# Hybrid layer: gated linear attention, RWKV-style recurrence, output projection and feed-forward

A Trainium2 kernel in raw Bass, and a series of changes to it. Each change is traced through the code, then its result is given.

The kernel keeps all its working data in one SBUF arena of 53,200 fp32 columns and eight PSUM banks, and every engine runs its own program, ordered against the others by semaphores. A norm and `GH` attention heads come first, then `NP` = 8 channel pairs, then the output projection and the feed-forward block. In the pair loop each trip has 48 slots, in which the 16 chunk steps of pair i - 1 (`chunk_side`) are interleaved with the projections of pair i (`first_phase`); `second_phase` then prepares the chunk matrices of pair i. The tensor engine fills banks and raises `done`, and the scalar and vector engines empty them and raise `out_of`. On the vector engine `st` adds one to `v_step` and waits for it, with 29 such steps per trip.

## The inputs

The reference program's inputs, by name, type and shape:

~~~text
x_prompt: float32 [1, 1024, 1024]
x_sample: float32 [8, 1, 1024]
state_shift: float32 [1, 8, 1024]
state_wkv: float32 [1, 8, 16, 64, 64]
state_gla: float32 [1, 8, 4, 128, 256]
norm_mix: float32 [1, 1024]
w_in: float32 [1, 1024, 7312]
mu_shift: float32 [1, 3200]
rwkv_w0: float32 [1, 1024]
rwkv_w2: float32 [1, 64, 1024]
rwkv_a0: float32 [1, 1024]
rwkv_a2: float32 [1, 64, 1024]
rwkv_k_k: float32 [1, 1024]
rwkv_k_a: float32 [1, 1024]
rwkv_r_k: float32 [1, 16, 64]
rwkv_lnx_g: float32 [1, 1024]
rwkv_lnx_b: float32 [1, 1024]
vres_w1: float32 [0, 1024, 32]
vres_mu: float32 [0, 32]
vres_w2: float32 [0, 32, 1024]
vres_v0: float32 [0, 1024]
gla_a2: float32 [1, 16, 512]
gla_ab: float32 [1, 512]
gla_norm_g: float32 [1, 256]
w_o: float32 [1, 1024, 1024]
norm_ffn: float32 [1, 1024]
ffn_w_gu: float32 [1, 1024, 5632]
ffn_w_down: float32 [1, 2816, 1024]
norm_final: float32 [1024]
~~~

## The kernel

This version passes the check below. Parts that the changes do not touch are left out, as marked.

~~~python
from contextlib import ExitStack
import concourse.bass as bass
from concourse import mybir
F32 = mybir.dt.float32
F32R = mybir.dt.float32r
I32 = mybir.dt.int32
ACT = mybir.ActivationFunctionType
ALU = mybir.AluOpType
AX_X = mybir.AxisListType.X
P = 128
D = 1024
KT = D // P
T = 1024
NS = 8
TS = T + NS
XC = T + 2 * NS
HD = 64
NP = D // P
CR = 64
NC = T // CR
GH = 4
DK = 128
DV = 256
VT = DV // P
CG = 128
NG = T // CG
F = 2816
FT = F // P
NORM_EPS = 1e-6
GN_EPS = 64e-5
GLA_EPS = 1e-5
GATE_NORM = 16.0
HALF_DECAY = 0.5 * float(2.718281828459045) ** -0.5
XB = [(0, 348), (348, 346), (694, 346)]
XT = [(0, 348), (348, 346), (694, 338)]
TB = [(0, 344), (344, 344), (688, 344)]
PB = [(0, 342), (342, 342), (684, 340)]
LEVELS = [2, 4, 8, 16, 32]
C_ONES, C_BONES, C_ID, C_IDS, C_NIDS = 0, 128, 256, 384, 448
C_MG, C_MK, C_ML, C_M2, C_M2T, C_OFF = 512, 640, 768, 832, 896, 960
C_MGB = C_OFF + 64 * len(LEVELS)
C_OFFB = C_MGB + 128
C_RR = C_OFFB + 128 * len(LEVELS)
C_RG = C_RR + T
C_CAUSAL = C_RG + T
C_DELTA = C_CAUSAL + 128
C_EPS = C_DELTA + NS
NCONST = C_EPS + 3
(P_MUR, P_MUK, P_MUV, P_W0, P_A0, P_KK, P_KA, P_RK, P_LNG, P_LNB) = range(10)
P_CMUR, P_CMUK, P_CMUV, P_HW0, P_HA0, P_CKA = range(10, 16)
NPAR = 16
W_R, W_K, W_V, W_G = 0, 1024, 2048, 3072
W_LORA = 4096
WP = 4224
G_Q, G_K, G_V, G_B = 0, 1024, 2048, 4096
WG = 6144
def hybrid_step(nc, xT, prevT, gains, consts, w_lo, w_glo, mu_lo, w_gla, w_gla2, glapar, w_pair, par,
                gla_s, wkv_s, w_o, w_gu, w_d, yT, shT, wkvp, glap, wkvs, glas):
    with ExitStack() as ctx:
        def rounded(name, off, n):
            with ExitStack() as below:
                if off:
                    below.enter_context(nc.sbuf_tensor(name + "_below", [P, off], F32))
                return below.enter_context(nc.sbuf_tensor(name, [P, n], F32R))
        A0 = 24832 + NCONST + 3 * KT
        A0 += -A0 % 8
        WOUT, WFFN = A0 + 8264, 24832 + C_BONES
        MGHR = [rounded(f"merged_high{kt}", kt * TS, TS) for kt in range(KT)]
        MGLR = [rounded(f"merged_low{kt}", 8320 + kt * TS, TS) for kt in range(KT)]
        WOHR = [rounded(f"wo_high{j}", WOUT + 1024 * j, D) for j in range(2)]
        WOLR = [rounded(f"wo_low{j}", WOUT + 2048 + 1024 * j, D) for j in range(2)]
        XHR = MGHR
        XLR = [rounded(f"x_low{kt}", 8256 + kt * TS, TS) for kt in range(KT)]
        WGHR = [rounded(f"gate_up_high{q}", WFFN + 2048 * q, D) for q in range(2)]
        WGLR = [rounded(f"gate_up_low{q}", WFFN + 2048 * q + 1024, D) for q in range(2)]
        arena = ctx.enter_context(nc.sbuf_tensor("arena", [P, 53200], F32))
        bank = [ctx.enter_context(nc.psum_tensor(f"bank{n}", [P, 512], F32)) for n in range(8)]
        def sem(name):
            return ctx.enter_context(nc.semaphore(name))
        def at(off, *dims):
            n = 1
            for d in dims:
                n *= d
            assert off + n <= 53200
            v = arena[:, off:off + n]
            if len(dims) == 1:
                return v
            names = "abcd"[:len(dims)]
            return v.rearrange("p (" + " ".join(names) + ") -> p " + " ".join(names),
                               **{names[j]: dims[j] for j in range(1, len(dims))})
        XN = at(0, KT, XC)
        MG = at(8320, KT, TS)
        WB = at(16576, WG)
        PAR = at(22720, NP, NPAR)
        MULO = at(22880, 2)
        GPAR = at(22882, GH + VT)
        CUR = at(22890, 24)
        GCUR = at(22914, 1)
        LO = at(22920, XC)
        SMALL = 23960
        CON = at(24832, NCONST)
        ONES = CON[:, C_ONES:C_ONES + 128]
        BONES = CON[:, C_BONES:C_BONES + 128]
        IDF = CON[:, C_ID:C_ID + 128]
        IDS = CON[:, C_IDS:C_IDS + 64]
        NIDS = CON[:, C_NIDS:C_NIDS + 64]
        GAINS = at(24832 + NCONST, 3, KT)
        EPS = [CON[:, C_EPS + j:C_EPS + j + 1] for j in range(3)]
        N_SQ = [at(A0 + 1032 * j, TS) for j in range(2)]
        N_RS = at(A0 + 2064, TS)
        N_WLO = at(A0 + 3096, KT, 128)
        N_T0 = at(A0 + 4120, 1 + XC)
        N_WGLO = at(A0 + 5168, KT, 16)
        o = A0
        def take(n):
            nonlocal o
            s = o
            o += n + (-n % 8)
            return s
        GLO = at(take(XC), XC)
        E0 = at(take(TS), TS)
        LA = at(take(TS), TS)
        GB = at(take(T), T)
        EPG = at(take(T), T)
        EMG = at(take(T), T)
        GK_ = at(take(TS), TS)
        GQ_ = at(take(TS), TS)
        TGB = at(take(2 * TS), VT, TS)
        VTM = at(take(9 * DV), 9, DV)
        ATT = at(take(T), NG, CG)
        KTM = at(take(T), NG, CG)
        OG = at(take(2 * TS), VT, TS)
        SP = [at(take(DV), DV) for _ in range(2)]
        SF = at(take(DV), DV)
        GSQ = at(take(2 * TS), VT, TS)
        GS0 = at(take(NS * DV), NS, DV)
        VEXP = at(take(NS * DV), NS, DV)
        GKS = at(take(128), 128)
        GA2 = at(take(128), 128)
        GDM = at(take(NG), NG)
        GDE = at(take(NG), NG)
        GF = at(take(NG), NG)
        GAS = at(take(NS), NS)
# ... lines 144 to 147 left out
        X_ = at(t0ofs, NC, CR)
        kofs = take(TS)
        K = at(kofs, TS)
        R = at(take(TS), TS)
        V = at(take(TS), TS)
        aofs = take(TS)
        A = at(aofs, TS)
        BE = at(aofs, T)
        PPB = [at(aofs + 1024 * j, 8, 2 * CR) for j in range(2)]
        KE = at(take(T), T)
        ldofs = take(TS)
        LD = at(ldofs, TS)
        B = at(ldofs, T)
        PP = at(ldofs, NC, CR)
        KP = at(take(TS), TS)
        KP_END = o
        EM = at(take(TS), TS)
        epofs = take(NC * 65)
        EP = at(epofs, NC, 65)
        GTB = [at(epofs, 8, 2 * CR), at(16576 + WP, 8, 2 * CR)]
        RK = at(take(TS), TS)
        TG = at(take(TS), TS)
        O = at(take(T), T)
        AR = at(take(2 * T), NC, 2, CR)
        GT = at(take(T), NC, CR)
        AK = at(take(2 * T), NC, 2, CR)
        Y = at(take(T), NC, CR)
        YB = [at(take(T), 8, 2 * CR), CON[:, C_RG:C_RG + T].rearrange("p (a b) -> p a b", b=2 * CR)]
        VTT = at(take(T), NC, CR)
        KTT = at(take(T), NC, CR)
        BTT = at(take(T), NC, CR)
        SS = [at(take(HD), HD) for _ in range(2)]
        SD = at(take(HD), HD)
        RH = at(take(HD), HD)
        U = at(take(HD), HD)
        DC = at(take(NC), NC)
        LNP = at(take(2), 2)
        pair_end = o
        assert max(gla_end, pair_end) <= 53200, (gla_end, pair_end)
        Q_R, Q_KP, Q_V, Q_KK, Q_KA, Q_W = range(6)
        SV = at(SMALL, 6, NP, NS)
        SB = at(SMALL + 384, NP, NS)
        STG = at(SMALL + 448, NP, NS)
        SO = at(SMALL + 512, NP, NS)
        SM_END = SMALL + 576
# ... lines 193 to 197 left out
        QQ = at(s_, 6, HD)
        SA = at(s_ + 384, HD)
        OO = at(s_ + 448, HD)
        ST = at(s_ + 512, 8)
        O2 = at(s_ + 520, 2 * HD)
        OSQ = at(s_ + 648, HD)
        assert s_ + 712 <= 22720 and KP_END >= A0 + 8192
        MGH = at(0, KT, TS)
        assert KP_END == WOUT
        f_ = WOUT
        WOH = [at(f_ + 1024 * j, KT, 128) for j in range(2)]
        WOL = [at(f_ + 2048 + 1024 * j, KT, 128) for j in range(2)]
        F_SQ = [at(A0 + TS * kt, TS) for kt in range(KT)]
        F_RS = at(f_ + 4096, TS)
        XH = at(0, KT, TS)
        XL = at(8256, KT, TS)
        H = at(16576, KT, TS)
        w_ = WFFN
        WGH = [at(w_ + 2048 * j, KT, 128) for j in range(2)]
        WGL = [at(w_ + 2048 * j + 1024, KT, 128) for j in range(2)]
        assert C_BONES + 4096 <= C_EPS and C_ONES + 128 <= C_BONES
        f0 = A0
        ACTV = at(f0, FT, TS)
        assert f0 + FT * TS <= 53200, f0
        KH = FT // 2
        WD0 = [at(w_ + 2048 * j, KH, 128) for j in range(2)]
        WD = [at(8320 + 4096, FT, 128), at(8320, FT, 128)]
        Y_SQ = [at(TS * kt, TS) for kt in range(KT)]
        Y_RS = at(WFFN, TS)
# ... lines 227 to 299 left out
        osq_ready = sem("sample_root_ready")
        mg_ready = sem("merged_ready")
        h_loaded = sem("h_loaded")
        wo_loaded = [sem(f"wo_loaded{j}") for j in range(2)]
        mg_hi, mg_lo = sem("merged_high_ready"), sem("merged_low_ready")
        wo_hi, wo_lo = sem("wo_high_ready"), sem("wo_low_ready")
        sq2, sq3 = sem("ffn_square_ready"), sem("final_square_ready")
        xn2_ready, x_hi, x_lo = sem("ffn_input_ready"), sem("ffn_input_high_ready"), sem("ffn_input_low_ready")
        gu_loaded = [sem(f"gate_up_loaded{j}") for j in range(2)]
        gu_hi, gu_lo = sem("gate_up_high_ready"), sem("gate_up_low_ready")
        wd0_loaded = [sem(f"first_down_loaded{j}") for j in range(2)]
        wd_loaded = [sem(f"down_loaded{j}") for j in range(2)]
        yn_ready = sem("y_ready")
        stored, shift_stored = sem("stored"), sem("shift_stored")
        J_NORM, J_LO, J_GLO = 1, 2, 3
        J_GLA, PER_GLA = 3, 6
        J_PAIR, PER_PAIR = J_GLA + GH * PER_GLA, 10
        J_WO = J_PAIR + NP * PER_PAIR
        J_N2 = J_WO + KT + 1
        J_FFN = J_N2
        J_DOWN = J_FFN + 2 * FT
        J_N3 = J_DOWN + KT + 1
        SLOTS = 3 * NC
        PRODUCTS = [(job, b, kt, n) for job, n in (("W", 1), ("A", 1), ("K", KT), ("R", KT), ("N", 1), ("V", KT))
                    for b in range(3) for kt in range(n)]
        def slot(m):
            return m * (SLOTS - 2) // len(PRODUCTS)
        ends = {(job, b): slot(m) for m, (job, b, kt, n) in enumerate(PRODUCTS) if kt == n - 1}
        JOB = {"W": 1, "A": 2, "K": 3, "R": 4, "N": 5, "V": 6}
        def base(i):
            return J_PAIR if isinstance(i, int) and i == 0 else i * PER_PAIR + (J_PAIR - 2)
        YBANK = (7, 4)
# ... lines 332 to 392 left out
        def _(pool):
# ... lines 394 to 405 left out
            with pool.Fori(0, NP) as i:
                pool.wait_ge(s_ready, i * (NC + 1) + (NC + 1))
                pool.nop(nofuse=True)
                pool.dma_start(wkvp[i, :, :], SS[0]).then_inc(s_stored, 16)
            pool.wait_ge(sv_ready, 12)
            nc.gpsimd.tensor_tensor(S1, QQ[:, Q_V, :].unsqueeze(2).to_broadcast([P, HD, HD]),
                                    QQ[:, Q_KP, :].unsqueeze(1).to_broadcast([P, HD, HD]), ALU.mult).then_inc(pool_step, 1)
        @block.tensor
        def _(pe):
            def mm(out, lhsT, rhs, start, stop):
                return nc.tensor.matmul(out, lhsT, rhs, start=start, stop=stop)
            def gate(s, value):
                pe.wait_ge(s, value)
                pe.nop(nofuse=True)
            def project(weight, src, blocks, before):
                for b, (c0, n) in enumerate(blocks):
                    gate(out_of[b], before)
                    for kt in range(KT):
                        last = mm(bank[b][0:weight(kt).shape[1], 0:n], weight(kt), src[:, kt, c0:c0 + n],
                                  kt == 0, kt == KT - 1)
                    last.then_inc(done[b], 1)
# ... lines 427 to 513 left out
            HALVES = [slice(64 * e, 64 * e + 64) for e in range(2)]
# ... lines 515 to 534 left out
            def chunk_step(i, c, stage):
                S = SS[c % 2]
# ... lines 537 to 547 left out
                if stage == 2:
# ... lines 549 to 555 left out
                    for r in HALVES:
                        mm(ob[r, cols], VTT[r, c, :], AK[r, c, 1, :], True, False)
                        mm(ob[r, cols], S[r, :], AR[r, c, 1, :], False, False)
                        last = mm(ob[r, cols], U[r, :], GT[r, c, :], False, True)
                    last.then_inc(o_done, 1)
            def head_sums(src, blocks, before):
                for b, (c0, n) in enumerate(blocks):
                    gate(out_of[b], before)
                    mm(bank[b][:, 0:n], BONES, src[:, c0:c0 + n], True, True).then_inc(done[b], 1)
            def merge_gate(m, before):
                b, kt = divmod(m, KT)
                c0, n = XT[b]
                if kt == 0:
                    gate(out_of[b], before)
                last = mm(bank[b][:, 0:n], WB[:, W_G + kt * 128:W_G + kt * 128 + 128],
                          XN[:, kt, c0:c0 + n], kt == 0, kt == KT - 1)
                if kt == KT - 1:
                    last.then_inc(done[b], 1)
            def chunk_products(i, previous):
                job = base(i) + 6
                if previous:
                    gate(o_ready, (i - 1) * 2 + 2)
                    head_sums(O, PB, job)
                    job = job + 1
                gate(gram_in, i * 4 + 4)
                for n_, (src, idn) in enumerate(((V, IDS), (KE, IDS), (BE, NIDS))):
                    for hf in range(2):
                        m = 2 * n_ + hf
                        if m >= 2:
                            gate(tr_ready, i * 6 + (m - 1))
                        for c in range(8):
                            for r in HALVES:
                                last = mm(bank[6 + m % 2][r, c * CR:(c + 1) * CR],
                                          src[r, (8 * hf + c) * CR:(8 * hf + c + 1) * CR], idn[r, :], True, True)
                        last.then_inc(tr_done, 1)
                for q in range(4):
                    if q:
                        gate(gram_ready, i * 12 + 3 * q)
                    for g, src in ((3, BE), (4, KE)):
                        for c in range(4):
                            for r in HALVES:
                                cc = 4 * q + c
                                last = mm(bank[g][r, c * 128:(c + 1) * 128], src[r, cc * CR:(cc + 1) * CR],
                                          AR[r, cc, :, :].rearrange("p a t -> p (a t)"), True, True)
                        last.then_inc(gram_done, 1)
                    for c in range(4):
                        for r in HALVES:
                            cc = 4 * q + c
                            last = mm(bank[5][r, c * CR:(c + 1) * CR], AR[r, cc, 0, :],
                                      BE[r, cc * CR:(cc + 1) * CR], True, True)
                    last.then_inc(gram_done, 1)
                if previous:
                    gate(var_sq, i)
                    head_sums(EM[:, 0:T], PB, job)
                    job = job + 1
                gate(tr_ready, i * 6 + 6)
                LAST = len(LEVELS) - 1
# ... lines 613 to 665 left out
            last.then_inc(sv_done, 1)
            pe.wait_ge(o_ready, 2 * NP)
            head_sums(O, PB, J_WO - 2)
            pe.wait_ge(var_sq, NP)
# ... lines 670 to 672 left out
            def split_products(b, n, wh, wl, xh, xl, c0):
                for kt in range(KT):
                    hi = wh[:, kt * P:kt * P + P]
                    xs = [x[kt][:, c0:c0 + n] for x in (xh, xl)]
                    mm(bank[b][:, 0:n], hi, xs[0], kt == 0, False)
                    mm(bank[b][:, 0:n], hi, xs[1], False, False)
                    last = mm(bank[b][:, 0:n], wl[:, kt * P:kt * P + P], xs[0], False, kt == KT - 1)
                last.then_inc(done[b], 1)
# ... lines 681 to 687 left out
            def mean_square(sq, bufs, before):
                for kt in range(KT):
                    pe.wait_ge(sq, kt + 1)
                    for b, (c0, n) in enumerate(TB):
                        if kt == 0:
                            pe.wait_ge(out_of[b], before)
                        last = mm(bank[b][:, 0:n], ONES, bufs[kt][:, c0:c0 + n], kt == 0, kt == KT - 1)
                        if kt == KT - 1:
                            last.then_inc(done[b], 1)
# ... lines 697 to 714 left out
            def down(m, odd, loads):
                gate(wd_loaded[odd], loads)
                for b, (c0, n) in enumerate(TB):
                    gate(out_of[b], m + J_DOWN)
                    for kt in range(FT):
                        last = mm(bank[b][:, 0:n], WD[odd][:, kt, :], ACTV[:, kt, c0:c0 + n], kt == 0, kt == FT - 1)
                    last.then_inc(done[b], 1)
# ... lines 722 to 727 left out
        def _(act):
            def f(out, in_, func, bias=0.0, scale=1.0):
                return nc.scalar.activation(out, in_, func, bias=bias, scale=scale)
# ... lines 731 to 749 left out
            with act.Fori(0, GH) as h:
                j0 = h * PER_GLA + J_GLA
                act.wait_ge(g_head, h + 1)
                for b, (c0, n) in enumerate(XT):
                    act.wait_ge(done[b], j0 + 1)
                    f(E0[:, c0:c0 + n], bank[b][:, 0:n], ACT.Abs, GCUR).then_inc(g_abs, 1)
                act.wait_ge(g_abs, h * 3 + 3)
# ... lines 757 to 759 left out
                for vt in range(VT):
                    for b, (c0, n) in enumerate(XT):
                        act.wait_ge(done[b], j0 + (2 + vt))
                        f(TGB[:, vt, c0:c0 + n], bank[b][:, 0:n], ACT.Tanh, scale=0.5).then_inc(out_of[b], 1)
                act.wait_ge(g_scan, h + 1)
# ... lines 765 to 787 left out
                for b, (c0, n) in enumerate(TB):
                    act.wait_ge(done[b], j0 + 6)
                    f(E0[:, c0:c0 + n], bank[b][:, 0:n], ACT.Sqrt, EPS[2], 1.0 / DV).then_inc(out_of[b], 1)
            def first_phase(i, s):
                j0 = base(i)
                def tanh(dst, job, b, bias):
                    c0, n = XT[b]
                    act.wait_ge(done[b], j0 + JOB[job])
                    f(dst[:, c0:c0 + n], bank[b][:, 0:n], ACT.Tanh, CUR[:, bias:bias + 1], 0.5).then_inc(out_of[b], 1)
                def mix(job, b, mu):
                    c0, n = XB[b]
                    act.wait_ge(done[b], j0 + JOB[job])
                    if job != "K" and b == 0:
                        act.wait_ge(out_of[2], j0 + (4 if job == "V" else 3))
                    f(T0[:, 1 + c0:1 + c0 + n], bank[b][:, 0:n], ACT.Copy, scale=CUR[:, mu:mu + 1]).then_inc(mu_ready, 1)
                def squares_of_k():
                    act.wait_ge(out_of[2], j0 + 3)
                    f(EM, K, ACT.Square, scale=CUR[:, P_KK:P_KK + 1]).then_inc(ksq, 1)
                def root(b):
                    c0, n = TB[b]
                    act.wait_ge(done[b], j0 + JOB["N"])
                    f(EM[:, c0:c0 + n], bank[b][:, 0:n], ACT.Sqrt).then_inc(out_of[b], 1)
                def decays():
                    act.wait_ge(ldr, i + 1)
                    f(EP[:, :, 1:65], B.rearrange("p (c t) -> p c t", t=CR), ACT.Exp).then_inc(ept, 1)
                    f(SV[:, Q_W, i, :], LD[:, T:TS], ACT.Exp).then_inc(ept, 1)
                def inverse_decays():
                    act.wait_ge(kk_ready, i + 1)
                    f(EM[:, 0:T], B, ACT.Exp, scale=-1.0).then_inc(ept, 1)
                for b in range(3):
                    if s == ends["W", b] + 1:
                        tanh(LD, "W", b, P_HW0)
                    if s == ends["A", b] + 1:
                        tanh(A, "A", b, P_HA0)
                    for job, mu in (("K", P_MUK), ("R", P_MUR), ("V", P_MUV)):
                        if s == ends[job, b] + 1:
                            mix(job, b, mu)
                    if s == ends["N", b] + 1:
                        root(b)
                if s == ends["A", 2] + 3:
                    decays()
                if s == ends["K", 2] + 2:
                    squares_of_k()
                if s == SLOTS:
                    inverse_decays()
            def chunk_side(i, s):
                c = s // 3
                if s % 3 == 0:
                    act.wait_ge(s_ready, i * (NC + 1) + (c + 1))
                    f(SD, SS[c % 2], ACT.Copy, scale=DC[:, c:c + 1]).then_inc(s_scaled, 1)
                if s % 3 == 2 and c % 8 == 7:
                    act.wait_ge(o_done, i * NC + (c + 1))
                    nc.scalar.copy(O[:, (c - 7) * CR:(c + 1) * CR], bank[6 + c // 8][:, :]).then_inc(o_ready, 1)
            def norm_square(i, job):
                act.wait_ge(out_of[2], job)
                f(EM[:, 0:T], O, ACT.Square).then_inc(var_sq, 1)
            def norm_root(i, job):
                for b, (c0, n) in enumerate(PB):
                    act.wait_ge(done[b], job)
                    f(EM[:, c0:c0 + n], bank[b][:, 0:n], ACT.Sqrt, EPS[1], 1.0 / HD).then_inc(out_of[b], 1)
            def second_phase(i, previous):
                job = base(i) + 6
                act.wait_ge(gram_in, i * 4 + 4)
                for n_, dst in enumerate((VTT, KTT, BTT)):
                    for hf in range(2):
                        m = 2 * n_ + hf
                        act.wait_ge(tr_done, i * 6 + (m + 1))
                        nc.scalar.copy(dst[:, 8 * hf:8 * hf + 8, :].rearrange("p a b -> p (a b)"),
                                       bank[6 + m % 2][:, :]).then_inc(tr_ready, 1)
                if previous:
                    norm_square(i, job + 1)
                    norm_root(i, job + 2)
                    job = job + 2
                for lv in range(len(LEVELS) + 1):
                    for hf in range(2):
                        act.wait_ge(inv_yr, i * 11 + (1 if lv == 0 else 2 * lv + hf))
                        for e in range(2):
                            r = slice(64 * e, 64 * e + 64)
                            nc.scalar.copy(YB[hf][r, :, r], Y[r, 8 * hf:8 * hf + 8, :]).then_inc(inv_yb, 1)
                    for b, (c0, n) in enumerate(XT):
                        if lv != (3, 4, 4)[b]:
                            continue
                        if previous and b == 0:
                            act.wait_ge(merged, i)
                        act.wait_ge(done[b], job + 1)
                        f(TG[:, c0:c0 + n], bank[b][:, 0:n], ACT.Tanh, scale=0.5).then_inc(out_of[b], 1)
            act.wait_ge(p_start, 1)
            for s in range(SLOTS + 1):
                first_phase(0, s)
            second_phase(0, False)
            with act.Fori(1, NP) as i:
                act.wait_ge(p_start, i + 1)
                for s in range(SLOTS):
                    chunk_side(i - 1, s)
                    first_phase(i, s)
                first_phase(i, SLOTS)
                second_phase(i, True)
            for s in range(SLOTS):
                chunk_side(NP - 1, s)
            act.wait_ge(sv_done, 1)
            for g in range(3):
                for q in range(2):
# ... lines 890 to 901 left out
            def wo_high(m):
                act.wait_ge(wo_loaded[m % 2], 16 * (m // 2 + 1))
                nc.scalar.copy(WOHR[m % 2][:, :], WOL[m % 2].rearrange("p k n -> p (k n)")).then_inc(wo_hi, 1)
# ... lines 905 to 909 left out
            def squares(bufs, ready, job, kt):
                act.wait_ge(out_of[2], job + kt + 1)
                f(bufs[kt], H[:, kt, :], ACT.Square).then_inc(ready, 1)
            def inverse_roots(dst, job):
                for b, (c0, n) in enumerate(TB):
                    act.wait_ge(done[b], job)
                    f(dst[:, c0:c0 + n], bank[b][:, 0:n], ACT.Ln, EPS[0], 1.0 / D).then_inc(out_of[b], 1)
                for b, (c0, n) in enumerate(TB):
                    act.wait_ge(out_of[b], job)
                    f(dst[:, c0:c0 + n], dst[:, c0:c0 + n], ACT.Exp, scale=-0.5).then_inc(rs_ready, 1)
            for kt in range(KT):
                if kt + 2 < KT:
# ... lines 922 to 924 left out
            def gate_up_high(ft, q):
                act.wait_ge(gu_loaded[q], ft * 16 + 16)
                nc.scalar.copy(WGHR[q][:, :], WGL[q].rearrange("p k n -> p (k n)")).then_inc(gu_hi, 1)
            def silu(ft):
                for b, (c0, n) in enumerate(TB):
                    act.wait_ge(done[b], ft * 2 + (J_FFN + 1))
                    f(ACTV[:, ft, c0:c0 + n], bank[b][:, 0:n], ACT.Silu).then_inc(out_of[b], 1)
# ... lines 932 to 946 left out
        def _(dve):
            V_ = nc.vector
            steps = [0]
            def step(ins):
                ins.then_inc(v_step, 1)
                steps[0] += 1
                dve.wait_ge(v_step, steps[0])
            def loop_step(i, per):
                base, n = steps[0], [0]
                def inner(ins):
                    ins.then_inc(v_step, 1)
                    n[0] += 1
                    dve.wait_ge(v_step, i * per + (base + n[0]))
                def end(passes):
                    assert n[0] == per, n[0]
                    steps[0] = base + per * passes
                return inner, end
            def over(a, n):
                return a.unsqueeze(1).to_broadcast([a.shape[0], n, a.shape[1]])
            def each(a, n):
                return a.unsqueeze(2).to_broadcast([a.shape[0], a.shape[1], n])
# ... lines 968 to 977 left out
            for kt in range(KT):
                V_.scalar_tensor_tensor(XN[:, kt, 0:TS], XN[:, kt, 0:TS], GAINS[:, 0, kt:kt + 1], N_RS,
                                        ALU.mult, ALU.mult).then_inc(xn_ready, 1)
            def shift(dst, t0, rest, ready, job):
                for b, (c0, n) in enumerate(XB):
                    dve.wait_ge(mu_ready, ready(b))
                    m = min(n, T - c0)
                    ins = V_.scalar_tensor_tensor(dst[:, c0:c0 + m], bank[b][:, 0:m], rest, t0[:, c0:c0 + m],
                                                  ALU.mult, ALU.add)
                    if b == 2:
                        ins = V_.scalar_tensor_tensor(dst[:, T:TS], bank[b][:, T - c0:TS - c0], rest,
                                                      t0[:, 1 + TS:1 + XC], ALU.mult, ALU.add)
                    ins.then_inc(out_of[b], 1)
# ... lines 991 to 997 left out
            with dve.Fori(0, GH) as h:
# ... lines 999 to 1003 left out
                for b, (c0, n) in enumerate(XT):
                    dve.wait_ge(g_abs, h * 3 + (b + 1))
                    V_.tensor_scalar(LA[:, c0:c0 + n], bank[b][:, 0:n], GCUR, 0.0, ALU.add, ALU.min).then_inc(out_of[b], 1)
                dve.wait_ge(out_of[2], j0 + 1)
                dve.wait_ge(g_ln, h + 1)
                st(V_.tensor_tensor(LA, LA, E0, ALU.subtract))
# ... lines 1010 to 1017 left out
                for b, (c0, n) in enumerate(XT):
                    dve.wait_ge(done[b], j0 + 4)
                    m = min(n, T - c0)
                    ins = V_.tensor_tensor(GK_[:, c0:c0 + m], bank[b][:, 0:m], EMG[:, c0:c0 + m], ALU.mult)
# ... lines 1022 to 1024 left out
                for b, (c0, n) in enumerate(XT):
                    dve.wait_ge(done[b], j0 + 5)
                    m = min(n, T - c0)
                    ins = V_.scalar_tensor_tensor(GQ_[:, c0:c0 + m], bank[b][:, 0:m], DK ** -0.5, EPG[:, c0:c0 + m],
# ... lines 1029 to 1054 left out
                for b in range(3):
                    dve.wait_ge(out_of[b], j0 + 6)
                st(V_.reciprocal(E0, E0))
                for vt in range(VT):
# ... lines 1059 to 1066 left out
            def par1(j):
                return CUR[:, j:j + 1]
            def first_phase(i, s, st):
                j0 = base(i)
                mu0 = i * 9 + 3
                def log_decay():
                    for b in range(3):
                        dve.wait_ge(out_of[b], j0 + 1)
                    st(V_.tensor_scalar(LD, LD, -HALF_DECAY, -HALF_DECAY, ALU.mult, ALU.add))
                    V_.tensor_tensor_scan(B, CON[:, C_RR:C_RR + T], B, 0.0, ALU.mult, ALU.add).then_inc(ldr, 1)
                def rate():
                    for b in range(3):
                        dve.wait_ge(out_of[b], j0 + 2)
                    st(V_.tensor_scalar(A, A, 0.5, 0.5, ALU.mult, ALU.add))
                    st(V_.tensor_scalar(KP, A, par1(P_KA), par1(P_CKA), ALU.mult, ALU.add))
                def shift_block(dst, job, b, rest):
                    c0, n = XB[b]
                    dve.wait_ge(mu_ready, mu0 + (3 * "KRV".index(job) + b + 1))
                    m = min(n, T - c0)
                    ins = V_.scalar_tensor_tensor(dst[:, c0:c0 + m], bank[b][:, 0:m], par1(rest), T0[:, c0:c0 + m],
                                                  ALU.mult, ALU.add)
                    if b == 2:
                        ins = V_.scalar_tensor_tensor(dst[:, T:TS], bank[b][:, T - c0:TS - c0], par1(rest),
                                                      T0[:, 1 + TS:1 + XC], ALU.mult, ALU.add)
                    ins.then_inc(out_of[b], 1)
                def scale_k():
                    dve.wait_ge(out_of[2], j0 + 3)
                    st(V_.tensor_tensor(KP, KP, K, ALU.mult))
                def unit_k(b):
                    c0, n = TB[b]
                    dve.wait_ge(out_of[b], j0 + 5)
                    st(V_.tensor_scalar(EM[:, c0:c0 + n], EM[:, c0:c0 + n], 1e-12, None, ALU.max))
                    st(V_.reciprocal(EM[:, c0:c0 + n], EM[:, c0:c0 + n]))
                def kk():
                    V_.scalar_tensor_tensor(K, K, par1(P_KK), EM, ALU.mult, ALU.mult).then_inc(kk_ready, 1)
                    dve.wait_ge(kk_ready, i + 1)
                    st(V_.tensor_tensor(A, K, A, ALU.mult))
                def keep_samples():
                    dve.wait_ge(out_of[2], j0 + 6)
                    for q, src in ((Q_R, R), (Q_KP, KP), (Q_KK, K), (Q_KA, A), (Q_V, V)):
                        st(V_.tensor_copy(SV[:, q, i, :], src[:, T:TS]))
                def decayed_keys():
                    dve.wait_ge(ept, i * 3 + 3)
                    V_.tensor_tensor(KE, KP[:, 0:T], EM[:, 0:T], ALU.mult).then_inc(gram_in, 1)
                    V_.tensor_tensor(BE, BE, EM[:, 0:T], ALU.mult).then_inc(gram_in, 1)
                for b in range(3):
                    for dst, job, rest in ((K, "K", P_CMUK), (R, "R", P_CMUR), (V, "V", P_CMUV)):
                        if s == ends[job, b] + 1:
                            shift_block(dst, job, b, rest)
                    if s == ends["N", 2] + 2 + 3 * b:
                        unit_k(b)
                if s == ends["W", 2] + 2:
                    log_decay()
                if s == ends["A", 2] + 4:
                    rate()
                if s == ends["K", 2] + 2:
                    scale_k()
                if s == ends["N", 2] + 11:
                    kk()
                if s == SLOTS:
                    keep_samples()
                    decayed_keys()
            def chunk_side(i, s):
                c = s // 3
                if s % 3 == 0:
                    dve.wait_ge(rhs_done, i * NC + (c + 1))
                    V_.tensor_copy(RH, bank[3][:, 0:HD]).then_inc(rhs_ready, 1)
                if s % 3 == 1:
                    dve.wait_ge(u_done, i * NC + (c + 1))
                    V_.tensor_copy(U, bank[4][:, 0:HD]).then_inc(u_ready, 1)
                if s % 3 == 2:
                    dve.wait_ge(s_done, i * NC + (c + 1))
                    dve.wait_ge(s_scaled, i * NC + (c + 1))
                    V_.scalar_tensor_tensor(SS[(c + 1) % 2], bank[5][:, 0:HD], DC[:, c:c + 1], SD,
                                            ALU.mult, ALU.add).then_inc(s_ready, 1)
            def centre(i, job, st):
                st(V_.tensor_copy(LNP, PAR[:, i, P_LNG:P_LNG + 2]))
                dve.wait_ge(o_ready, i * 2 + 2)
                for b, (c0, n) in enumerate(PB):
                    dve.wait_ge(done[b], job)
                    V_.scalar_tensor_tensor(O[:, c0:c0 + n], bank[b][:, 0:n], -1.0 / HD, O[:, c0:c0 + n],
                                            ALU.mult, ALU.add).then_inc(out_of[b], 1)
# ... lines 1149 to 1158 left out
                    st(V_.scalar_tensor_tensor(O, TG[:, 0:T], 1.0, O, ALU.add, ALU.mult))
                    st(V_.tensor_copy(STG[:, i, :], TG[:, T:TS]))
                    st(V_.tensor_copy(SB[:, i, :], RK[:, T:TS]))
                    V_.tensor_tensor(MG[:, i, 0:T], MG[:, i, 0:T], O, ALU.add).then_inc(merged, 1)
            def second_phase(i, previous, st):
                job = base(i) + 6
                K3 = K[:, 0:T].rearrange("p (c t) -> p c t", t=CR)
                R3 = R[:, 0:T].rearrange("p (c t) -> p c t", t=CR)
                V_.tensor_tensor(AR[:, :, 0, :], K3, EP[:, :, 0:CR], ALU.mult).then_inc(gram_in, 1)
                V_.tensor_tensor(AR[:, :, 1, :], R3, EP[:, :, 1:CR + 1], ALU.mult).then_inc(gram_in, 1)
                st(V_.tensor_copy(DC, EP[:, :, CR]))
                if previous:
                    centre(i - 1, job + 1, st)
                    job = job + 2
                for q in range(4):
                    cs = slice(4 * q, 4 * q + 4)
                    dve.wait_ge(gram_done, i * 12 + (3 * q + 1))
                    g4 = bank[3][:, :].rearrange("p (c a t) -> p c a t", a=2, t=CR)
                    V_.tensor_tensor(GTB[q // 2][:, 4 * (q % 2):4 * (q % 2) + 4, :].rearrange("p c (h t) -> p c h t", t=CR),
                                     g4[:, :, 0:1, :].to_broadcast([P, 4, 2, CR]),
                                     over(CON[:, C_MGB:C_MGB + 2 * CR], 4).rearrange("p c (h t) -> p c h t", t=CR),
                                     ALU.mult)
                    V_.tensor_tensor(Y[:, cs, :], g4[:, :, 0, :], over(CON[:, C_M2T:C_M2T + CR], 4), ALU.mult)
                    V_.tensor_tensor(GT[:, cs, :], g4[:, :, 1, :], over(CON[:, C_MG + CR:C_MG + 2 * CR], 4),
                                     ALU.mult).then_inc(gram_ready, 1)
                    dve.wait_ge(gram_done, i * 12 + (3 * q + 2))
                    V_.tensor_tensor(AK[:, cs, :, :].rearrange("p c a t -> p c (a t)"),
                                     bank[4][:, :].rearrange("p (c t) -> p c t", t=2 * CR),
                                     over(CON[:, C_MK:C_MK + 2 * CR], 4), ALU.mult).then_inc(gram_ready, 1)
                    dve.wait_ge(gram_done, i * 12 + (3 * q + 3))
                    V_.tensor_tensor(X_[:, cs, :], bank[5][:, 0:4 * CR].rearrange("p (c t) -> p c t", t=CR),
                                     over(CON[:, C_M2:C_M2 + CR], 4), ALU.mult).then_inc(gram_ready, 1)
                dve.wait_ge(gram_ready, i * 12 + 12)
                V_.tensor_tensor(X_, over(IDS, NC), X_, ALU.subtract).then_inc(inv_xr, 1)
                V_.tensor_tensor(Y, over(IDS, NC), Y, ALU.subtract).then_inc(inv_yr, 1)
                for lv in range(len(LEVELS)):
                    for hf in range(2):
# ... lines 1196 to 1218 left out
                    if lv == 2:
                        V_.scalar_tensor_tensor(RK, R, par1(P_RK), KP, ALU.mult, ALU.mult).then_inc(rkr, 1)
                for b, (c0, n) in enumerate(TB):
                    dve.wait_ge(done[b], job + 2)
                    V_.tensor_tensor(RK[:, c0:c0 + n], bank[b][:, 0:n], V[:, c0:c0 + n], ALU.mult).then_inc(out_of[b], 1)
                if previous:
                    dve.wait_ge(s_stored, i * 16)
                V_.memset(SS[0], 0.0).then_inc(s_ready, 1)
            def begin(i):
                V_.memset(T0[:, 0:1], 0.0)
                V_.memset(EP[:, :, 0:1], 1.0)
                V_.tensor_copy(CUR[:, 0:NPAR], PAR[:, i, :]).then_inc(p_start, 1)
                dve.wait_ge(p_start, i + 1)
            begin(0)
            for s in range(SLOTS + 1):
                first_phase(0, s, step)
            second_phase(0, False, step)
            with dve.Fori(1, NP) as i:
                st, end = loop_step(i - 1, 29)
                begin(i)
                for s in range(SLOTS):
                    chunk_side(i - 1, s)
                    first_phase(i, s, st)
                first_phase(i, SLOTS, st)
                second_phase(i, True, st)
                end(NP - 1)
            for s in range(SLOTS):
                chunk_side(NP - 1, s)
            centre(NP - 1, J_WO - 1, step)
            for part in range(5):
# ... lines 1249 to 1258 left out
            def vec(q):
                return QQ[:, q, :]
# ... lines 1261 to 1289 left out
            def wo_low(m):
                dve.wait_ge(wo_hi, m + 1)
                V_.tensor_tensor(WOLR[m % 2][:, :], WOL[m % 2].rearrange("p k n -> p (k n)"), WOHR[m % 2][:, :].bitcast(F32), ALU.subtract).then_inc(wo_lo, 1)
# ... lines 1293 to 1301 left out
            def gate_up_low(job, q):
                dve.wait_ge(gu_hi, job + 1)
                V_.tensor_tensor(WGLR[q][:, :], WGL[q].rearrange("p k n -> p (k n)"), WGHR[q][:, :].bitcast(F32), ALU.subtract).then_inc(gu_lo, 1)
            def up(ft):
                for b, (c0, n) in enumerate(TB):
                    dve.wait_ge(out_of[b], ft * 2 + (J_FFN + 1))
                    dve.wait_ge(done[b], ft * 2 + (J_FFN + 2))
                    V_.tensor_tensor(ACTV[:, ft, c0:c0 + n], bank[b][:, 0:n], ACTV[:, ft, c0:c0 + n],
                                     ALU.mult).then_inc(out_of[b], 1)
# ... lines 1311 to 1333 left out
def constants():
# ... lines 1335 to 1348 left out
    c[:, C_MGB:C_MGB + 128] = head & np.tile(strict, (1, 2))
# ... lines 1350 to 1354 left out
    for n, m in enumerate(LEVELS):
        off = (t[:, None] // (2 * m) == j[None] // (2 * m)) & (t[:, None] // m > j[None] // m)
        c[:, C_OFF + 64 * n:C_OFF + 64 * n + 64] = off
        c[:, C_OFFB + 128 * n:C_OFFB + 128 * n + 128] = head & np.tile(off, (1, 2))
# ... lines 1359 to 1364 left out
def kernel(**inputs):
# ... lines 1366 to 1369 left out
    def chans(x):
        return x.T.reshape(KT, P, -1)
    def tiles(w, c0, n):
        return w[:, c0:c0 + n].reshape(-1, P, n).transpose(1, 0, 2).reshape(P, -1)
# ... lines 1374 to 1409 left out
    args = [nc.dram_tensor("in_" + k, v.shape, F32, kind="ExternalInput").ap() for k, v in ins.items()]
    args += [nc.dram_tensor("out_" + k, s, F32, kind="ExternalOutput").ap() for k, s in outs.items()]
# ... lines 1412 to 1423 left out
~~~

## The check

Each version is built for the chip and then run in the instruction-level simulator with its race detector on. The run must end, and the outputs must be finite and agree with the reference within bounds. A version can fail by a data race (a PSUM bank conflict among them), a semaphore race, a deadlock, NaN or inf, wrong values, a read of memory that it has not written, or a refusal by the build. The simulator fills memory that was never written with NaN and refuses most reads of bytes that still belong to an earlier tile.

## Change 1, to the kernel above

~~~diff
--- before.py
+++ after.py
@@ -573,12 +573,15 @@
                     last.then_inc(done[b], 1)
             def chunk_products(i, previous):
                 job = base(i) + 6
-                if previous:
-                    gate(o_ready, (i - 1) * 2 + 2)
-                    head_sums(O, PB, job)
-                    job = job + 1
-                gate(gram_in, i * 4 + 4)
-                for n_, (src, idn) in enumerate(((V, IDS), (KE, IDS), (BE, NIDS))):
+                gate(gram_in, i * 4 + 2)
+                for n_, (src, idn) in enumerate(((KE, IDS), (BE, NIDS), (V, IDS))):
+                    if n_ == 1 and previous:
+                        gate(o_ready, (i - 1) * 2 + 2)
+                        head_sums(O, PB, job)
+                        job = job + 1
+                    if n_ == 2:
+                        for b in range(3):
+                            gate(out_of[b], base(i) + JOB["V"])
                     for hf in range(2):
                         m = 2 * n_ + hf
                         if m >= 2:
@@ -588,16 +591,19 @@
                                 last = mm(bank[6 + m % 2][r, c * CR:(c + 1) * CR],
                                           src[r, (8 * hf + c) * CR:(8 * hf + c + 1) * CR], idn[r, :], True, True)
                         last.then_inc(tr_done, 1)
+                gate(gram_in, i * 4 + 4)
                 for q in range(4):
-                    if q:
-                        gate(gram_ready, i * 12 + 3 * q)
                     for g, src in ((3, BE), (4, KE)):
+                        if q:
+                            gate(gram_ready, i * 12 + (3 * q + g - 5))
                         for c in range(4):
                             for r in HALVES:
                                 cc = 4 * q + c
                                 last = mm(bank[g][r, c * 128:(c + 1) * 128], src[r, cc * CR:(cc + 1) * CR],
                                           AR[r, cc, :, :].rearrange("p a t -> p (a t)"), True, True)
                         last.then_inc(gram_done, 1)
+                    if q:
+                        gate(gram_ready, i * 12 + 3 * q)
                     for c in range(4):
                         for r in HALVES:
                             cc = 4 * q + c
@@ -828,7 +834,7 @@
                     decays()
                 if s == ends["K", 2] + 2:
                     squares_of_k()
-                if s == SLOTS:
+                if s == ends["N", 2] + 10:
                     inverse_decays()
             def chunk_side(i, s):
                 c = s // 3
@@ -847,8 +853,7 @@
                     f(EM[:, c0:c0 + n], bank[b][:, 0:n], ACT.Sqrt, EPS[1], 1.0 / HD).then_inc(out_of[b], 1)
             def second_phase(i, previous):
                 job = base(i) + 6
-                act.wait_ge(gram_in, i * 4 + 4)
-                for n_, dst in enumerate((VTT, KTT, BTT)):
+                for n_, dst in enumerate((KTT, BTT, VTT)):
                     for hf in range(2):
                         m = 2 * n_ + hf
                         act.wait_ge(tr_done, i * 6 + (m + 1))
@@ -872,7 +877,7 @@
                         act.wait_ge(done[b], job + 1)
                         f(TG[:, c0:c0 + n], bank[b][:, 0:n], ACT.Tanh, scale=0.5).then_inc(out_of[b], 1)
             act.wait_ge(p_start, 1)
-            for s in range(SLOTS + 1):
+            for s in range(SLOTS):
                 first_phase(0, s)
             second_phase(0, False)
             with act.Fori(1, NP) as i:
@@ -880,7 +885,6 @@
                 for s in range(SLOTS):
                     chunk_side(i - 1, s)
                     first_phase(i, s)
-                first_phase(i, SLOTS)
                 second_phase(i, True)
             for s in range(SLOTS):
                 chunk_side(NP - 1, s)
@@ -1101,10 +1105,6 @@
                     V_.scalar_tensor_tensor(K, K, par1(P_KK), EM, ALU.mult, ALU.mult).then_inc(kk_ready, 1)
                     dve.wait_ge(kk_ready, i + 1)
                     st(V_.tensor_tensor(A, K, A, ALU.mult))
-                def keep_samples():
-                    dve.wait_ge(out_of[2], j0 + 6)
-                    for q, src in ((Q_R, R), (Q_KP, KP), (Q_KK, K), (Q_KA, A), (Q_V, V)):
-                        st(V_.tensor_copy(SV[:, q, i, :], src[:, T:TS]))
                 def decayed_keys():
                     dve.wait_ge(ept, i * 3 + 3)
                     V_.tensor_tensor(KE, KP[:, 0:T], EM[:, 0:T], ALU.mult).then_inc(gram_in, 1)
@@ -1121,10 +1121,9 @@
                     rate()
                 if s == ends["K", 2] + 2:
                     scale_k()
-                if s == ends["N", 2] + 11:
+                if s == ends["N", 2] + 9:
                     kk()
-                if s == SLOTS:
-                    keep_samples()
+                if s == ends["N", 2] + 12:
                     decayed_keys()
             def chunk_side(i, s):
                 c = s // 3
@@ -1162,6 +1161,8 @@
                     V_.tensor_tensor(MG[:, i, 0:T], MG[:, i, 0:T], O, ALU.add).then_inc(merged, 1)
             def second_phase(i, previous, st):
                 job = base(i) + 6
+                if previous:
+                    dve.wait_ge(o_done, i * NC)
                 K3 = K[:, 0:T].rearrange("p (c t) -> p c t", t=CR)
                 R3 = R[:, 0:T].rearrange("p (c t) -> p c t", t=CR)
                 V_.tensor_tensor(AR[:, :, 0, :], K3, EP[:, :, 0:CR], ALU.mult).then_inc(gram_in, 1)
@@ -1170,6 +1171,9 @@
                 if previous:
                     centre(i - 1, job + 1, st)
                     job = job + 2
+                dve.wait_ge(out_of[2], base(i) + JOB["V"])
+                for q, src in ((Q_R, R), (Q_KP, KP), (Q_KK, K), (Q_KA, A), (Q_V, V)):
+                    st(V_.tensor_copy(SV[:, q, i, :], src[:, T:TS]))
                 for q in range(4):
                     cs = slice(4 * q, 4 * q + 4)
                     dve.wait_ge(gram_done, i * 12 + (3 * q + 1))
@@ -1230,7 +1234,7 @@
                 V_.tensor_copy(CUR[:, 0:NPAR], PAR[:, i, :]).then_inc(p_start, 1)
                 dve.wait_ge(p_start, i + 1)
             begin(0)
-            for s in range(SLOTS + 1):
+            for s in range(SLOTS):
                 first_phase(0, s, step)
             second_phase(0, False, step)
             with dve.Fori(1, NP) as i:
@@ -1239,7 +1243,6 @@
                 for s in range(SLOTS):
                     chunk_side(i - 1, s)
                     first_phase(i, s, st)
-                first_phase(i, SLOTS, st)
                 second_phase(i, True, st)
                 end(NP - 1)
             for s in range(SLOTS):
~~~

The change moves `kk`, `inverse_decays` and `decayed_keys` into earlier slots, transposes KE and BE before V, puts the sample copies in `second_phase`, and gates the gram products per bank. Two things are to be checked: whether the scalar engine's copies of `bank[6]` and `bank[7]` into O finish before the KE transposes write those banks, and whether DC is rewritten only after the last state update has read it.

`chunk_side(i - 1, s)` on the scalar engine copies `bank[6]` into O in slot 23 and `bank[7]` in slot 47. `inverse_decays` now runs in slot 41, and its `ept` lets `decayed_keys` raise `gram_in` to `i * 4 + 2` in slot 43. The gate on that count says nothing of the slot 47 copy, and `gate(o_ready, (i - 1) * 2 + 2)` stands under `n_ == 1`, behind both KE transposes. The one with m = 1 writes `bank[7]` unordered against its copy, which is a fault.

In slot 47 the state update reads DC column 15 and writes SS[0]. Behind it stand the two AR products and `st(V_.tensor_copy(DC, EP[:, :, CR]))`. The last `v_step` wait is in `kk`, slot 40. `o_done` at `i * NC` comes from products on SS[1], U and VTT, which need nothing of this update. No wait covers the update's read, so the DC write races with it. Either fault is enough to end the run: two queue entries separate this pair, while the first matmul into `bank[7]` stands behind sixteen into `bank[6]`.

Verdict: it fails with a data race.

Result: the version failed with a data race.

~~~text
RaceCondition: Single-core race (core 0)
WRITE(arena) without proper synchronization with prior op READ(arena) which is DVE instruction #374, but this WRITE is only synchronized with DVE instructions through #371.
Prior Instruction I-5418 : DVE TensorScalarPtr wait:S[state_scaled]>=R[DVE_tmp_5405] out=[dt.float32@arena_set+52760:[[53200, 128], [1, 64]]] in=[dt.float32@bank5_set:[[512, 128], [1, 64]], dt.float32@arena_set+53095:[[53200, 128], [1, 1]], dt.float32@arena_set+52888:[[53200, 128], [1, 64]]] op0=AluOpType.mult reverse0=False op1=AluOpType.add reverse1=False apply_transpose=False is_tensor_scalar_addr=False is_scalar_tensor_tensor=True is_tensor_tensor_scan=False negate_second_output=False  update:S[state_ready]++1
[cut]
~~~

## Change 2, to the kernel above

~~~diff
--- before.py
+++ after.py
@@ -573,31 +573,39 @@
                     last.then_inc(done[b], 1)
             def chunk_products(i, previous):
                 job = base(i) + 6
-                if previous:
-                    gate(o_ready, (i - 1) * 2 + 2)
-                    head_sums(O, PB, job)
-                    job = job + 1
-                gate(gram_in, i * 4 + 4)
-                for n_, (src, idn) in enumerate(((V, IDS), (KE, IDS), (BE, NIDS))):
+                gate(gram_in, i * 4 + 2)
+                for n_, (src, idn) in enumerate(((KE, IDS), (BE, NIDS), (V, IDS))):
+                    if n_ == 1 and previous:
+                        gate(o_ready, (i - 1) * 2 + 2)
+                        head_sums(O, PB, job)
+                        job = job + 1
+                    if n_ == 2:
+                        for b in range(3):
+                            gate(out_of[b], base(i) + JOB["V"])
                     for hf in range(2):
                         m = 2 * n_ + hf
                         if m >= 2:
                             gate(tr_ready, i * 6 + (m - 1))
+                        elif previous:
+                            gate(o_ready, (i - 1) * 2 + (m + 1))
                         for c in range(8):
                             for r in HALVES:
                                 last = mm(bank[6 + m % 2][r, c * CR:(c + 1) * CR],
                                           src[r, (8 * hf + c) * CR:(8 * hf + c + 1) * CR], idn[r, :], True, True)
                         last.then_inc(tr_done, 1)
+                gate(gram_in, i * 4 + 4)
                 for q in range(4):
-                    if q:
-                        gate(gram_ready, i * 12 + 3 * q)
                     for g, src in ((3, BE), (4, KE)):
+                        if q:
+                            gate(gram_ready, i * 12 + (3 * q + g - 5))
                         for c in range(4):
                             for r in HALVES:
                                 cc = 4 * q + c
                                 last = mm(bank[g][r, c * 128:(c + 1) * 128], src[r, cc * CR:(cc + 1) * CR],
                                           AR[r, cc, :, :].rearrange("p a t -> p (a t)"), True, True)
                         last.then_inc(gram_done, 1)
+                    if q:
+                        gate(gram_ready, i * 12 + 3 * q)
                     for c in range(4):
                         for r in HALVES:
                             cc = 4 * q + c
@@ -828,7 +836,7 @@
                     decays()
                 if s == ends["K", 2] + 2:
                     squares_of_k()
-                if s == SLOTS:
+                if s == ends["N", 2] + 10:
                     inverse_decays()
             def chunk_side(i, s):
                 c = s // 3
@@ -847,8 +855,7 @@
                     f(EM[:, c0:c0 + n], bank[b][:, 0:n], ACT.Sqrt, EPS[1], 1.0 / HD).then_inc(out_of[b], 1)
             def second_phase(i, previous):
                 job = base(i) + 6
-                act.wait_ge(gram_in, i * 4 + 4)
-                for n_, dst in enumerate((VTT, KTT, BTT)):
+                for n_, dst in enumerate((KTT, BTT, VTT)):
                     for hf in range(2):
                         m = 2 * n_ + hf
                         act.wait_ge(tr_done, i * 6 + (m + 1))
@@ -872,7 +879,7 @@
                         act.wait_ge(done[b], job + 1)
                         f(TG[:, c0:c0 + n], bank[b][:, 0:n], ACT.Tanh, scale=0.5).then_inc(out_of[b], 1)
             act.wait_ge(p_start, 1)
-            for s in range(SLOTS + 1):
+            for s in range(SLOTS):
                 first_phase(0, s)
             second_phase(0, False)
             with act.Fori(1, NP) as i:
@@ -880,7 +887,6 @@
                 for s in range(SLOTS):
                     chunk_side(i - 1, s)
                     first_phase(i, s)
-                first_phase(i, SLOTS)
                 second_phase(i, True)
             for s in range(SLOTS):
                 chunk_side(NP - 1, s)
@@ -1101,10 +1107,6 @@
                     V_.scalar_tensor_tensor(K, K, par1(P_KK), EM, ALU.mult, ALU.mult).then_inc(kk_ready, 1)
                     dve.wait_ge(kk_ready, i + 1)
                     st(V_.tensor_tensor(A, K, A, ALU.mult))
-                def keep_samples():
-                    dve.wait_ge(out_of[2], j0 + 6)
-                    for q, src in ((Q_R, R), (Q_KP, KP), (Q_KK, K), (Q_KA, A), (Q_V, V)):
-                        st(V_.tensor_copy(SV[:, q, i, :], src[:, T:TS]))
                 def decayed_keys():
                     dve.wait_ge(ept, i * 3 + 3)
                     V_.tensor_tensor(KE, KP[:, 0:T], EM[:, 0:T], ALU.mult).then_inc(gram_in, 1)
@@ -1121,10 +1123,9 @@
                     rate()
                 if s == ends["K", 2] + 2:
                     scale_k()
-                if s == ends["N", 2] + 11:
+                if s == ends["N", 2] + 9:
                     kk()
-                if s == SLOTS:
-                    keep_samples()
+                if s == ends["N", 2] + 12:
                     decayed_keys()
             def chunk_side(i, s):
                 c = s // 3
@@ -1162,6 +1163,8 @@
                     V_.tensor_tensor(MG[:, i, 0:T], MG[:, i, 0:T], O, ALU.add).then_inc(merged, 1)
             def second_phase(i, previous, st):
                 job = base(i) + 6
+                if previous:
+                    dve.wait_ge(o_done, i * NC)
                 K3 = K[:, 0:T].rearrange("p (c t) -> p c t", t=CR)
                 R3 = R[:, 0:T].rearrange("p (c t) -> p c t", t=CR)
                 V_.tensor_tensor(AR[:, :, 0, :], K3, EP[:, :, 0:CR], ALU.mult).then_inc(gram_in, 1)
@@ -1170,6 +1173,9 @@
                 if previous:
                     centre(i - 1, job + 1, st)
                     job = job + 2
+                dve.wait_ge(out_of[2], base(i) + JOB["V"])
+                for q, src in ((Q_R, R), (Q_KP, KP), (Q_KK, K), (Q_KA, A), (Q_V, V)):
+                    st(V_.tensor_copy(SV[:, q, i, :], src[:, T:TS]))
                 for q in range(4):
                     cs = slice(4 * q, 4 * q + 4)
                     dve.wait_ge(gram_done, i * 12 + (3 * q + 1))
@@ -1230,7 +1236,7 @@
                 V_.tensor_copy(CUR[:, 0:NPAR], PAR[:, i, :]).then_inc(p_start, 1)
                 dve.wait_ge(p_start, i + 1)
             begin(0)
-            for s in range(SLOTS + 1):
+            for s in range(SLOTS):
                 first_phase(0, s, step)
             second_phase(0, False, step)
             with dve.Fori(1, NP) as i:
@@ -1239,7 +1245,6 @@
                 for s in range(SLOTS):
                     chunk_side(i - 1, s)
                     first_phase(i, s, st)
-                first_phase(i, SLOTS, st)
                 second_phase(i, True, st)
                 end(NP - 1)
             for s in range(SLOTS):
~~~

The change moves the decayed-key work into earlier slots, transposes KE and BE before V, and gates the first two transposes on `o_ready` and the gram products per bank. Two things are to be checked: whether the `o_ready` counts order the copies out of `bank[6]` and `bank[7]` before the KE transposes, and whether the last state update has finished reading DC when `second_phase` rewrites it.

`o_ready` rises twice per pair in `chunk_side`: slot 23 copies `bank[6]`, slot 47 copies `bank[7]`. Before pair i - 1 the count is `(i - 1) * 2`. The transpose m = 0 writes `bank[6]` after `(i - 1) * 2 + 1`, and m = 1 writes `bank[7]` after `(i - 1) * 2 + 2`. Each bank is copied before it is overwritten.

DC column 15 is the scalar operand of the state update in slot 47, which writes SS[0] and raises `s_ready`. `second_phase` then waits for `o_done` at `i * NC`, issues two AR products and rewrites all 16 columns of DC. `o_done` for chunk 15 follows products on SS[1], VTT and U; none needs SS[0], so it does not cover the update. The last `v_step` wait on this queue is that of `kk` in slot 40.

The DC write is therefore unordered against that read. The Trainium skill's VectorE page reports that one intervening DVE op removed the stale read-after-write that it measured; two stand here, so a chip may well be unharmed, but the page gives no such measurement for a write after a read, and the race detector's rule is broken.

Verdict: it fails with a data race.

Result: the version failed with a data race.

~~~text
RaceCondition: Single-core race (core 0)
WRITE(arena) without proper synchronization with prior op READ(arena) which is DVE instruction #374, but this WRITE is only synchronized with DVE instructions through #371.
Prior Instruction I-5424 : DVE TensorScalarPtr wait:S[state_scaled]>=R[DVE_tmp_5411] out=[dt.float32@arena_set+52760:[[53200, 128], [1, 64]]] in=[dt.float32@bank5_set:[[512, 128], [1, 64]], dt.float32@arena_set+53095:[[53200, 128], [1, 1]], dt.float32@arena_set+52888:[[53200, 128], [1, 64]]] op0=AluOpType.mult reverse0=False op1=AluOpType.add reverse1=False apply_transpose=False is_tensor_scalar_addr=False is_scalar_tensor_tensor=True is_tensor_tensor_scan=False negate_second_output=False  update:S[state_ready]++1
[cut]
~~~

## Change 3, to the kernel above

~~~diff
--- before.py
+++ after.py
@@ -573,31 +573,39 @@
                     last.then_inc(done[b], 1)
             def chunk_products(i, previous):
                 job = base(i) + 6
-                if previous:
-                    gate(o_ready, (i - 1) * 2 + 2)
-                    head_sums(O, PB, job)
-                    job = job + 1
-                gate(gram_in, i * 4 + 4)
-                for n_, (src, idn) in enumerate(((V, IDS), (KE, IDS), (BE, NIDS))):
+                gate(gram_in, i * 4 + 2)
+                for n_, (src, idn) in enumerate(((KE, IDS), (BE, NIDS), (V, IDS))):
+                    if n_ == 1 and previous:
+                        gate(o_ready, (i - 1) * 2 + 2)
+                        head_sums(O, PB, job)
+                        job = job + 1
+                    if n_ == 2:
+                        for b in range(3):
+                            gate(out_of[b], base(i) + JOB["V"])
                     for hf in range(2):
                         m = 2 * n_ + hf
                         if m >= 2:
                             gate(tr_ready, i * 6 + (m - 1))
+                        elif previous:
+                            gate(o_ready, (i - 1) * 2 + (m + 1))
                         for c in range(8):
                             for r in HALVES:
                                 last = mm(bank[6 + m % 2][r, c * CR:(c + 1) * CR],
                                           src[r, (8 * hf + c) * CR:(8 * hf + c + 1) * CR], idn[r, :], True, True)
                         last.then_inc(tr_done, 1)
+                gate(gram_in, i * 4 + 4)
                 for q in range(4):
-                    if q:
-                        gate(gram_ready, i * 12 + 3 * q)
                     for g, src in ((3, BE), (4, KE)):
+                        if q:
+                            gate(gram_ready, i * 12 + (3 * q + g - 5))
                         for c in range(4):
                             for r in HALVES:
                                 cc = 4 * q + c
                                 last = mm(bank[g][r, c * 128:(c + 1) * 128], src[r, cc * CR:(cc + 1) * CR],
                                           AR[r, cc, :, :].rearrange("p a t -> p (a t)"), True, True)
                         last.then_inc(gram_done, 1)
+                    if q:
+                        gate(gram_ready, i * 12 + 3 * q)
                     for c in range(4):
                         for r in HALVES:
                             cc = 4 * q + c
@@ -828,7 +836,7 @@
                     decays()
                 if s == ends["K", 2] + 2:
                     squares_of_k()
-                if s == SLOTS:
+                if s == ends["N", 2] + 10:
                     inverse_decays()
             def chunk_side(i, s):
                 c = s // 3
@@ -847,8 +855,7 @@
                     f(EM[:, c0:c0 + n], bank[b][:, 0:n], ACT.Sqrt, EPS[1], 1.0 / HD).then_inc(out_of[b], 1)
             def second_phase(i, previous):
                 job = base(i) + 6
-                act.wait_ge(gram_in, i * 4 + 4)
-                for n_, dst in enumerate((VTT, KTT, BTT)):
+                for n_, dst in enumerate((KTT, BTT, VTT)):
                     for hf in range(2):
                         m = 2 * n_ + hf
                         act.wait_ge(tr_done, i * 6 + (m + 1))
@@ -872,7 +879,7 @@
                         act.wait_ge(done[b], job + 1)
                         f(TG[:, c0:c0 + n], bank[b][:, 0:n], ACT.Tanh, scale=0.5).then_inc(out_of[b], 1)
             act.wait_ge(p_start, 1)
-            for s in range(SLOTS + 1):
+            for s in range(SLOTS):
                 first_phase(0, s)
             second_phase(0, False)
             with act.Fori(1, NP) as i:
@@ -880,7 +887,6 @@
                 for s in range(SLOTS):
                     chunk_side(i - 1, s)
                     first_phase(i, s)
-                first_phase(i, SLOTS)
                 second_phase(i, True)
             for s in range(SLOTS):
                 chunk_side(NP - 1, s)
@@ -1101,10 +1107,6 @@
                     V_.scalar_tensor_tensor(K, K, par1(P_KK), EM, ALU.mult, ALU.mult).then_inc(kk_ready, 1)
                     dve.wait_ge(kk_ready, i + 1)
                     st(V_.tensor_tensor(A, K, A, ALU.mult))
-                def keep_samples():
-                    dve.wait_ge(out_of[2], j0 + 6)
-                    for q, src in ((Q_R, R), (Q_KP, KP), (Q_KK, K), (Q_KA, A), (Q_V, V)):
-                        st(V_.tensor_copy(SV[:, q, i, :], src[:, T:TS]))
                 def decayed_keys():
                     dve.wait_ge(ept, i * 3 + 3)
                     V_.tensor_tensor(KE, KP[:, 0:T], EM[:, 0:T], ALU.mult).then_inc(gram_in, 1)
@@ -1121,10 +1123,9 @@
                     rate()
                 if s == ends["K", 2] + 2:
                     scale_k()
-                if s == ends["N", 2] + 11:
+                if s == ends["N", 2] + 9:
                     kk()
-                if s == SLOTS:
-                    keep_samples()
+                if s == ends["N", 2] + 12:
                     decayed_keys()
             def chunk_side(i, s):
                 c = s // 3
@@ -1162,6 +1163,9 @@
                     V_.tensor_tensor(MG[:, i, 0:T], MG[:, i, 0:T], O, ALU.add).then_inc(merged, 1)
             def second_phase(i, previous, st):
                 job = base(i) + 6
+                if previous:
+                    dve.wait_ge(o_done, i * NC)
+                    dve.wait_ge(s_ready, i * (NC + 1))
                 K3 = K[:, 0:T].rearrange("p (c t) -> p c t", t=CR)
                 R3 = R[:, 0:T].rearrange("p (c t) -> p c t", t=CR)
                 V_.tensor_tensor(AR[:, :, 0, :], K3, EP[:, :, 0:CR], ALU.mult).then_inc(gram_in, 1)
@@ -1170,6 +1174,9 @@
                 if previous:
                     centre(i - 1, job + 1, st)
                     job = job + 2
+                dve.wait_ge(out_of[2], base(i) + JOB["V"])
+                for q, src in ((Q_R, R), (Q_KP, KP), (Q_KK, K), (Q_KA, A), (Q_V, V)):
+                    st(V_.tensor_copy(SV[:, q, i, :], src[:, T:TS]))
                 for q in range(4):
                     cs = slice(4 * q, 4 * q + 4)
                     dve.wait_ge(gram_done, i * 12 + (3 * q + 1))
@@ -1230,7 +1237,7 @@
                 V_.tensor_copy(CUR[:, 0:NPAR], PAR[:, i, :]).then_inc(p_start, 1)
                 dve.wait_ge(p_start, i + 1)
             begin(0)
-            for s in range(SLOTS + 1):
+            for s in range(SLOTS):
                 first_phase(0, s, step)
             second_phase(0, False, step)
             with dve.Fori(1, NP) as i:
@@ -1239,7 +1246,6 @@
                 for s in range(SLOTS):
                     chunk_side(i - 1, s)
                     first_phase(i, s, st)
-                first_phase(i, SLOTS, st)
                 second_phase(i, True, st)
                 end(NP - 1)
             for s in range(SLOTS):
~~~

The change moves the decayed-key work into earlier slots, transposes KE and BE before V, and makes `second_phase` wait on `o_done` and `s_ready` before it writes AR and DC. Two things are to be checked: whether `s_ready` at `i * (NC + 1)` is reachable and covers the last read of DC, and whether each KE transpose writes `bank[6]` or `bank[7]` only after its copy into O.

`s_ready` rises once per pair at `V_.memset(SS[0], 0.0)` and once at each of the 16 state updates. When `second_phase(i, True, st)` begins, pairs 0 to i - 1 have each issued 17 increments, and the memset of pair i comes at its end. The count `i * (NC + 1)` equals everything issued so far, so it is reachable and needs every update complete, the one reading DC column 15 included. The scalar engine also reads DC, for SD; the vector engine waits for `s_scaled` at `(i - 1) * 16 + 16` in slot 47. Every read of DC is over before `st(V_.tensor_copy(DC, EP[:, :, CR]))`. Likewise `o_done` at `i * NC` covers the products that read AR.

`chunk_side` copies `bank[6]` into O in slot 23 and `bank[7]` in slot 47, each raising `o_ready`. The transpose m = 0 writes `bank[6]` behind `(i - 1) * 2 + 1`, and m = 1 writes `bank[7]` behind `(i - 1) * 2 + 2`. Both counts come from the copies of pair i - 1, which stand in front of `second_phase(i, True)` on the scalar engine and wait for nothing from the `chunk_products` of pair i, so each copy precedes the overwrite and no circle arises.

Verdict: it passes the check.

Result: the version passed the check.
